# A change to a kernel

A Trainium2 kernel in raw Bass. Each change is traced through the code before it is run; then its result is given, and at the end why.

## The inputs

From the reference program:

~~~python
D_MODEL = 1024
BATCH = 1
SEQ = 512
DEPTH = 2
CHUNK = 64
EPS = 1e-6
NEG_INF = -1e30
ATTN_HEADS = 8
ATTN_KV_HEADS = 2
ATTN_GROUP = ATTN_HEADS // ATTN_KV_HEADS
ATTN_HEAD_DIM = 64
ATTN_WIDTH = ATTN_HEADS * ATTN_HEAD_DIM
ATTN_KV_WIDTH = ATTN_KV_HEADS * ATTN_HEAD_DIM
WINDOW = 128
WINDOW_CHUNKS = WINDOW // CHUNK
BAND = WINDOW_CHUNKS * CHUNK
NUM_BUCKETS = 32
MAX_DISTANCE = 128
POOL_WIDTH = D_MODEL // 2
POOL_WINDOWS = (2, 4, 8, 16)
POOL_GROUPS = len(POOL_WINDOWS)
POOL_GROUP_DIM = POOL_WIDTH // POOL_GROUPS
SSM_WIDTH = D_MODEL
SSM_HEAD_DIM = 64
SSM_HEADS = SSM_WIDTH // SSM_HEAD_DIM
SSM_GROUPS = 4
SSM_HEADS_PER_GROUP = SSM_HEADS // SSM_GROUPS
SSM_STATE = 128
SSM_CONV = 4
SSM_CHUNK = CHUNK
SSM_CONV_DIM = SSM_WIDTH + 2 * SSM_GROUPS * SSM_STATE
N_BRANCHES = 3
IN_WIDTH = sum(IN_SPLITS)
kernel_name = "hybrid_gated_streaming_block"
_drawn_inputs = setup_inputs
def setup_inputs(seed: int = 0) -> dict:
    key = jax.random.key(seed)
    ks = jax.random.split(key, 24)
    f32 = jnp.float32
    def nrm(k, shape, sc):
        return jax.random.normal(k, shape, f32) * sc
    dt0 = jnp.exp(jax.random.uniform(ks[12], (DEPTH, SSM_HEADS), f32, float(np.log(1e-3)), float(np.log(1e-1))))
    return {
        'x': nrm(ks[0], (BATCH, SEQ, D_MODEL), 1.0),
        'c': nrm(ks[1], (BATCH, D_MODEL), 1.0),
        'w_ada': nrm(ks[2], (DEPTH, D_MODEL, 3 * D_MODEL), 0.5 * D_MODEL ** -0.5),
        'b_ada': nrm(ks[3], (DEPTH, 3 * D_MODEL), 0.02),
        'norm_w': 1.0 + nrm(ks[4], (DEPTH, D_MODEL), 0.02),
        'w_in': nrm(ks[5], (DEPTH, D_MODEL, IN_WIDTH), D_MODEL ** -0.5),
        'rel_bias': nrm(ks[6], (NUM_BUCKETS, ATTN_HEADS), 0.5),
        'attn_sinks': nrm(ks[7], (DEPTH, ATTN_HEADS), 1.0),
        'pool_w': nrm(ks[8], (DEPTH, POOL_GROUPS, POOL_GROUP_DIM, POOL_GROUP_DIM), POOL_GROUP_DIM ** -0.5),
        'pool_scale': 1.0 + nrm(ks[9], (DEPTH, POOL_WIDTH), 0.1),
        'conv_w': nrm(ks[10], (DEPTH, SSM_CONV, SSM_CONV_DIM), SSM_CONV ** -0.5),
        'conv_b': nrm(ks[11], (DEPTH, SSM_CONV_DIM), 0.02),
        'dt_bias': dt0 + jnp.log(-jnp.expm1(-dt0)),
        'a_log': jnp.log(jax.random.uniform(ks[13], (DEPTH, SSM_HEADS), f32, 1.0, 16.0)),
        'd_skip': 1.0 + nrm(ks[14], (DEPTH, SSM_HEADS), 0.1),
        'ssm_norm_w': 1.0 + nrm(ks[15], (DEPTH, SSM_WIDTH), 0.02),
        'w_pa': nrm(ks[16], (DEPTH, ATTN_WIDTH, D_MODEL), ATTN_WIDTH ** -0.5),
        'w_pb': nrm(ks[17], (DEPTH, POOL_WIDTH, D_MODEL), POOL_WIDTH ** -0.5),
        'w_pc': nrm(ks[18], (DEPTH, SSM_WIDTH, D_MODEL), SSM_WIDTH ** -0.5),
        'w_out': nrm(ks[19], (DEPTH, D_MODEL, D_MODEL), D_MODEL ** -0.5),
        'final_norm_w': 1.0 + nrm(ks[20], (D_MODEL,), 0.02),
    }
def setup_inputs(seed=0):
    import zlib
    import numpy as np
    out = dict(_drawn_inputs(seed))
    spreads = {}
    factors = {'norm_w': 6.944,
     'rel_bias': 4.758,
     'attn_sinks': 8.0,
     'pool_scale': 4.02,
     'conv_b': 64.0,
     'd_skip': 200.0,
     'ssm_norm_w': 192.149,
     'final_norm_w': 27.304,
     'a_log': 2.864}
    for name, (base, spread) in spreads.items():
        noise = np.random.default_rng([zlib.crc32(name.encode()), seed]).standard_normal(out[name].shape)
        drawn = base * np.exp(spread * noise) if base else spread * noise
        out[name] = __import__('jax').numpy.asarray(drawn.astype(out[name].dtype))
    for name, factor in factors.items():
        out[name] = (out[name] * factor).astype(out[name].dtype)
    return out
~~~

## The kernel

This version passes the check below. Parts that the changes do not touch are left out, as marked.

~~~python
from contextlib import ExitStack
import numpy as np
import concourse.bass as bass
from concourse import mybir
F32 = mybir.dt.float32
F32R = mybir.dt.float32r
ALU = mybir.AluOpType
ACT = mybir.ActivationFunctionType
AX_X = mybir.AxisListType.X
ds = bass.ds
P = 128
SEQ, D, DEPTH = 512, 1024, 2
CHUNK = 64
PAIR = 2 * CHUNK
PAIRS = SEQ // PAIR
KT = D // P
EPS = 1e-6
HEADS, KV, HD = 8, 2, 64
# ... lines 19 to 23 left out
BT_ = PW // P
SH, SG, SP_, SN = 16, 4, 64, 128
HPG = SH // SG
CONV = 4
CONV_DIM = D + 2 * SG * SN
CT = CONV_DIM // P
COL_Q, COL_K, COL_V, COL_GA = 0, 512, 640, 768
COL_U, COL_GP, COL_Z, COL_XBC = 1280, 1792, 2304, 3328
COL_DT = COL_XBC + CONV_DIM
COL_GL = COL_DT + SH
U_QKV, U_GA, U_Z, U_XBC, U_MIX, U_B, U_C, U_OUT, COUPLES = 0, 3, 5, 9, 17, 29, 37, 45, 49
MIX = 3
V_BADA, V_NORM, V_PSC, V_CB, V_CW, V_SNW = 0, 24, 32, 36, 52, 116
# ... lines 37 to 42 stand in the diff
PADD0 = tuple(sum(max(n - 1, 0) for n in OWN[:q]) for q in range(QUARTERS + 1))
# ... lines 44 to 50 left out
    half = BUCKETS // 2
# ... lines 52 to 62 left out
        self.eng, self.sem, self.n = eng, sem, 0
    def link(self, ins):
        ins.then_inc(self.sem, 1)
        self.n += 1
        self.eng.wait_ge(self.sem, self.n)
def build(nc, x, c, w_ada, b_ada, norm_w, w_in, rel_bias, attn_sinks, pool_w, pool_scale, conv_w, conv_b, dt_bias,
          a_log, d_skip, ssm_norm_w, w_pa, w_pb, w_pc, w_out, final_norm_w, onehot, inv_count, band, out):
    w_in_t = w_in.rearrange("l (k p) n -> l p k n", p=P)
# ... lines 71 to 78 left out
    with ExitStack() as ctx:
        def sb(name, shape, dt=F32):
            return ctx.enter_context(nc.sbuf_tensor(name, shape, dt))
        def sem(name):
            return ctx.enter_context(nc.semaphore(name))
        def sem2(name):
            return [sem(f"{name}{b}") for b in range(2)]
        xT = sb("xT", [P, KT, SEQ])
        h_hi = sb("h_hi", [P, KT, SEQ], F32R)
        h_lo = sb("h_lo", [P, KT, SEQ], F32R)
# ... lines 89 to 91 left out
        w_hi = sb("w_hi", [P, 2, KT, P], F32R)
        w_lo = sb("w_lo", [P, 2, KT, P], F32R)
        xbc = sb("xbc", [P, CT, SEQ])
        zs = sb("zs", [P, KT, SEQ])
        big = sb("big", [P, 10 * SEQ + 16])
        tmp = sb("tmp", [P, 5 * 1024 + 512])
        misc = sb("misc", [P, 2, SEQ])
        poolw = sb("poolw", [P, BT_, P])
        ident = sb("ident", [P, P])
        ones = sb("ones", [P, 1])
        seg0 = sb("seg0", [P, SH // 2 * P])
        cols = sb("cols", [P, DEPTH, V_ROWS])
        gmul = sb("gmul", [P, KT])
        fcol = sb("fcol", [P, 2 * KT])
        mod = sb("mod", [P, DEPTH, 2 * KT])
# ... lines 107 to 111 left out
        eps = sb("eps", [P, 1])
        sm = sb("sm", [P, 5, HEADS])
# ... lines 114 to 123 left out
        step_rows = nc.dram_tensor("step_rows", [PAIRS, SH, PAIR], F32).ap()
        exp_rows = nc.dram_tensor("exp_rows", [PAIRS, SH, PAIR], F32).ap()
# ... lines 126 to 133 left out
        h_tmp = [t[:, i * 512:(i + 1) * 512] for t in (buf_w, buf_r) for i in range(2)]
        sum_sq = buf_b
        g_log, g_inv, g_tmp = buf_r[:, 0:512], buf_x[:, 0:512], buf_x[:, 512:1024]
        main = [ctx.enter_context(nc.psum_tensor(f"main{b}", [P, SEQ], F32)) for b in range(2)]
        psA = ctx.enter_context(nc.psum_tensor("psA", [P, 1024], F32))
        psB = ctx.enter_context(nc.psum_tensor("psB", [P, 1024], F32))
        psC = ctx.enter_context(nc.psum_tensor("psC", [P, 1024], F32))
        psA_halves = psA[:, 0:512], psA[:, 512:1024]
        psC0, psC1 = psC[:, 0:512], psC[:, 512:1024]
        s_raw, s_split = sem2("raw_loaded"), sem2("w_split")
# ... lines 144 to 150 stand in the diff
        s_c0, s_const = sem("consts_filled"), sem("consts_done")
# ... lines 152 to 164 left out
        s_sq, s_sum, s_stat = sem("square_done"), sem("squares_added"), sem("stat_product")
        s_glog, s_gseed, s_gread = sem("group_log"), sem("group_seed"), sem("group_mean_read")
        rms = tuple(sem(f"rms_{n}") for n in ("mean", "root", "done", "spread"))
        s_h32, s_hhi, s_h = sem("h_f32"), sem("h_hi_done"), sem("h_ready")
# ... lines 169 to 185 left out
        s_yn, s_y = sem("y_norm_product"), sem("y_normed")
# ... lines 187 to 190 left out
        s_fn, s_fT, s_out = sem("final_scaled"), sem("final_transposed"), sem("out_written")
        s_fc = [sem(f"final_copied{t}") for t in range(PAIRS)]
        s_dve, s_act = sem("dve_chain"), sem("act_chain")
        block = ctx.enter_context(nc.Block())
        def at(buf, i):
            if isinstance(i, int):
                return buf[:, i]
            return buf[:, ds(i, 1)].rearrange("p a n -> p (a n)")
# ... lines 199 to 202 left out
        q_mean, q_root, q_inv, q_tmp = sm[:, 2, 0:4], sm[:, 2, 4:8], sm[:, 3, 0:4], sm[:, 3, 4:8]
        def heads_of(buf, h, n):
            return buf.rearrange("p (h n) -> p h n", h=h, n=n)
        stage_x = xbc[:, 0:8, :].rearrange("p a b -> p (a b)").rearrange("p (t n) -> p t n", n=D)
# ... lines 207 to 216 left out
        scaled = [buf_b, buf_x[:, 0:512], buf_x[:, 512:1024]]
        quarter_ps = [main[1]] + [psB[:, 512:1024]] * (QUARTERS - 1)
        wide_hi, wide_lo = ([t[:, 2 * i:2 * i + 2, :].rearrange("p a (k n) -> p (a k) n", n=P) for i in range(4)]
                            for t in (y_hi, y_lo))
# ... lines 221 to 229 stand in the diff
            if (l, u) == (0, 0):
                return couple_raw[0][:, :, b * P:(b + 1) * P], w_hi[:, b], w_lo[:, b]
            return raw[:, b], w_hi[:, b], w_lo[:, b]
# ... lines 233 to 244 stand in the diff
        @block.sync
        def _(sp):
# ... lines 247 to 264 left out
            def ada_slab(half, k, n):
                cols_ = w_ada_t[1, k, :, 0:2 * D].rearrange("p (w n) -> p w n", n=D)
                sp.dma_start(half_slab[n % 4].rearrange("p (w n) -> p w n", n=SEQ),
                             cols_[:, :, half * SEQ:(half + 1) * SEQ]).then_inc(s_ada[n % 4], 16)
            def load(l, u, b, w, col, kt=KT):
                if (l, u) == (0, U_GA):
# ... lines 271 to 277 stand in the diff
                for u in range(U_GA):
                    sp.dma_start(couple_raw[u][:, cut, :], w_in_t[0, :, cut, u * 2 * P:(u + 1) * 2 * P]
                                 ).then_inc(s_rawx[u][half], 16)
            for t in range(PAIRS):
                sp.dma_start(stage_x[:, t, :], x_t[:, t, :]).then_inc(s_xrow[t], 16)
# ... lines 283 to 296 left out
            def section(l, first, n, w, col, after_two=None):
                for j in range(0, n // 2):
                    for b in range(2):
                        load(l, first + j, b, w, (j * 2 + b) * P + col)
                        if first == U_Z:
                            if (j, b) == (2, 0):
                                after_two()
                            sp.wait_ge(s_gsu[b], l * (KT // 2) + j)
                            sp.dma_start(gate_slab[b], w_ada_t[l:l + 1, ds(j * 2 + b, 1), :, 2 * D:3 * D]
                                         .rearrange("a k p n -> (a k p) n")).then_inc(s_gsl[b], 16)
            for l in range(DEPTH):
                if l > 0:
                    sp.wait_ge(s_yo, l * (PAIRS - 1))
                sp.dma_start(dtraw.rearrange("p (k n) -> p k n", n=SH),
# ... lines 311 to 317 stand in the diff
                    sp.dma_start(band.rearrange("h (q r) -> h q r", r=BANDW),
# ... lines 319 to 341 left out
                def decay_rows(p):
                    for half in range(2):
                        first = step_rows.offset + (p * SH + half * SH // 2) * PAIR
                        sp.dma_start(decay[half], bass.AP(tensor=step_rows.tensor, offset=first,
                                                          ap=[[0, P], [1, SH // 2 * PAIR]])).then_inc(s_srow[half], 16)
                for p in range(0, PAIRS):
                    u = p * MIX + U_MIX
# ... lines 349 to 359 stand in the diff
                        sp.wait_ge(s_yd, l * PAIRS + p + 1)
                        decay_rows(p + 1)
                        load(l, u + MIX, 1, w_in_t, (p + 1) * P + COL_GP)
                        sp.wait_ge(s_yu, l * PAIRS + p + 1)
                        for e in range(2):
                            first = exp_rows.offset + ((p + 1) * SH + e) * PAIR
# ... lines 366 to 375 left out
                for m in range(0, KT):
                    load(l, m + U_B, 0, w_in_t, m * P + (COL_GL + D))
                    load(l, m + U_B, 1, w_pb_t, m * P, BT_)
                    next_slab(l, 0, m)
# ... lines 380 to 385 stand in the diff
                cut = slice(half * 512, (half + 1) * 512)
                sp.wait_ge(s_fc[0], half + 1)
                sp.dma_start(out_t[:, 0, cut], stage_x[:, 0, cut]).then_inc(s_out, 16)
            for t in range(1, PAIRS):
                sp.wait_ge(s_fc[t], 1)
# ... lines 391 to 393 left out
        def _(pool):
# ... lines 395 to 401 left out
            nc.gpsimd.affine_select(out=ident[:, :], in_=ident[:, :], compare_op=ALU.not_equal, fill=1.0,
                                    base=0, pattern=[[-1, P]], channel_multiplier=1).then_inc(s_ident, 1)
            nc.gpsimd.memset(ones[:, :], 1.0)
            alone(nc.gpsimd.memset(seg0[:, :], NEG_INF))
            for h in range(SH // 2):
                cut = seg0[:, h * P:(h + 1) * P]
                alone(nc.gpsimd.affine_select(out=cut, in_=cut, compare_op=ALU.not_equal, fill=0.0, base=0,
                                              pattern=[[-1, P]], channel_multiplier=1))
            pool.sem_inc(s_const, 1)
# ... lines 411 to 419 stand in the diff
            def section(l, first, n, kt1=KT):
                for j in range(0, n):
                    split(l, first + j, 0)
                    split(l, first + j, 1, kt1)
# ... lines 424 to 429 left out
            for l in range(DEPTH):
                if l == 0:
# ... lines 432 to 435 left out
                    for u, b in WIDE:
# ... lines 437 to 443 stand in the diff
                pool.wait_ge(s_dtw, l * 16 + 16)
# ... lines 445 to 450 left out
                for p in range(0, PAIRS):
# ... lines 452 to 457 left out
                    pool.wait_ge(s_ysq, l * PAIRS + p + 1)
# ... lines 459 to 480 stand in the diff
                if (k0, b) == (0, 0):
                    pe.wait_ge(s_evac[b], l * COUPLES + u)
                for k in range(k0, k1):
                    pe.wait_ge(s_split[b], part_count(l, u, k // BT_, b))
# ... lines 485 to 488 left out
                if k1 == KT:
                    last.then_inc(s_tile[b], 1)
                elif b == 0:
# ... lines 492 to 514 stand in the diff
            pe.wait_ge(s_crow, 16)
            nc.tensor.transpose(main[0][:, 0:KT], stage_e[0:KT, :], ident[0:KT, 0:KT]).then_inc(s_cT, 1)
            pe.wait_ge(s_const, 1)
            def x_rows(t):
                ps = psA if t % 2 == 0 else psB
# ... lines 520 to 540 left out
            def half_sums(half, j0=0, j1=KT):
                pe.wait_ge(s_adau, ADA0 + (half + 1) * KT)
                for j in range(j0, j1):
                    last = mm(psB[:, half * SEQ + j:half * SEQ + j + 1], ada_acc[half][:, j * P:(j + 1) * P],
                              ones[:, 0:1])
                if j1 == KT:
                    last.then_inc(s_adam, 1)
# ... lines 548 to 666 left out
            for l in range(DEPTH):
                if l == 0:
# ... lines 669 to 691 stand in the diff
                for k in range(KT):
                    mm(psC0[0:3 * SH, :], dt_w[:, k, :], h_hi[:, k, :], k == 0, False)
                    last = mm(psC0[0:3 * SH, :], dt_w[:, k, :], h_lo[:, k, :], False, k == KT - 1)
# ... lines 695 to 752 left out
                for k0, k1 in ((0, KT - 2), (KT - 2, KT)):
                    for b in range(2):
# ... lines 755 to 779 stand in the diff
                return nc.scalar.activation(o, i, func, **kw)
            def w_hi_half(l, u, b, half, kt=KT, free=None):
                raw_b, hi_b, _ = w_bufs(l, u, b)
                if free is not None:
                    act.wait_ge(*free)
                elif not is_wide(l, u):
                    act.wait_ge(s_tile[b], 1 if (l, u) == (0, 3) else l * COUPLES + u)
# ... lines 787 to 810 stand in the diff
                               (V_SNW, ssm_norm_w)):
                n = src.shape[1] // P
# ... lines 813 to 825 left out
            def x_out():
# ... lines 827 to 831 left out
# ... lines 832 to 840 stand in the diff
# ... lines 841 to 844 left out
                    f(scaled[2 - k % 2] if k else scaled[0], quarter_slab[q % 2][:, k], ACT.Copy, scale=fcol[:, k:k + 1]).then_inc(s_prod, 1)
# ... lines 846 to 866 left out
            for i, (u, b) in enumerate(WIDE):
                act.wait_ge(s_tile[b], u + 1)
                f(qkv[:, i], wide_ps[i], ACT.Copy).then_inc(s_evac[b], 1)
                if i < 2:
                    w_hi_part(0, U_GA, b)
            act.wait_ge(s_tile[1], U_GA)
            f(qkv[:, 5], main[1][:, :], ACT.Copy).then_inc(s_evac[1], 1)
# ... lines 874 to 890 stand in the diff
                            evac(u, b, qkv[:, 2 * u + b], ACT.Copy)
                act.wait_ge(s_evac[0], l * COUPLES + 3)
# ... lines 893 to 1007 left out
                def merged_hi(k):
                    act.wait_ge(s_acc, l * 2 * KT + k + (KT + 1))
                    f(at(h_hi, k), at(merged, k), ACT.Copy).then_inc(s_mh, 1)
                for k in range(0, KT - 1):
                    merged_hi(k)
                w_hi_part(l, U_OUT, 1)
# ... lines 1014 to 1028 stand in the diff
            tt, ts_, stt = nc.vector.tensor_tensor, nc.vector.tensor_scalar, nc.vector.scalar_tensor_tensor
            def add_squares(j, b, base):
# ... lines 1031 to 1048 stand in the diff
                    part = quarter_slab[q % 2][:, k]
                    done = ADAQ0[q] + n
                    if q > 0 and k == KT - 1:
                        dve.wait_ge(s_padd, PADD0[q + 1])
                        dve.wait_ge(s_adau, done)
# ... lines 1054 to 1070 left out
            def modulation(l, sums, k0, k1):
                n = k1 - k0
                shift, scale = sums[:, 0:n], sums[:, n:2 * n]
# ... lines 1074 to 1077 left out
            def half_mod(l, half):
                dve.wait_ge(s_adam, QUARTERS + half + 1)
                modulation(l, psB[:, half * SEQ:half * SEQ + KT], half * BT_, (half + 1) * BT_)
# ... lines 1081 to 1094 stand in the diff
                nc.vector.tensor_copy(xT[:, :, t * P:(t + 1) * P], ps[:, :].rearrange("p (k n) -> p k n", n=P)
# ... lines 1096 to 1124 left out
            ch.link(ts_(hpar[:, 3, :], hpar[:, 3, :], -1.0, None, ALU.mult))
# ... lines 1126 to 1139 stand in the diff
                dve.wait_ge(s_dtp, l + 1)
                ch.link(ts_(v, psC0[0:SH, :], hpar[:, 0, l:l + 1], None, ALU.add))
                tt(v, v, psC0[2 * SH:3 * SH, :], ALU.add).then_inc(s_dtx, 1)
                dve.wait_ge(s_dte, l + 1)
                ts_(u_, e_, 1.0, None, ALU.add).then_inc(s_dtu, 1)
# ... lines 1145 to 1358 left out
                merged_lo(KT - 1)
                ch.link(nc.vector.memset(sum_sq, 0.0))
                for j in range(0, KT // 2):
# ... lines 1362 to 1385 stand in the diff
    import concourse.bacc as bacc
# ... lines 1387 to 1401 left out
~~~

## The check

Each version is built for the chip and then run in the instruction-level simulator with its race detector on. The run must end, and the outputs must be finite and agree with the reference within bounds. A version can fail by a data race, a semaphore race, a deadlock, NaN or inf, wrong values, a read of memory that it has not written, or a refusal by the build. The simulator fills memory that was never written with NaN and refuses most reads of bytes that still belong to an earlier tile. The race detector takes semaphore waits and drains, with what follows from them, as order. Queue order serves between TensorE's matmuls and transposes, except in the row-tile case below; on another engine it does not order a compute instruction's write after an earlier compute instruction's read, whatever the distance. It also counts as data races, when nothing orders them, two engines on one PSUM bank and 32-partition quadrant, reads included; two matmuls from different row tiles of one tiling mode into one bank and quadrant; and two Pool instructions in which different Q7 cores both read or both write the same 16 partitions, the cores being counted from each operand's start partition. A wait on an engine's compute instruction covers its earlier compute instructions. Most reads of SBUF or PSUM bytes last written under another tensor's name are refused, padding included.

## Change 1, to the kernel above

~~~diff
--- before.py
+++ after.py
@@ -37,6 +37,7 @@
 V_ROWS = 124
 WIDE = [(0, 0), (0, 1), (1, 0), (1, 1), (2, 0)]
 QUARTERS = 4
+HALF = SEQ // 2
 OWN = (0, 3, 4, 3)
 BY_PE = (2, 3)
 PROD0 = tuple(sum(OWN[:q]) for q in range(QUARTERS))
@@ -144,7 +145,9 @@
         s_rawx = [[sem(f"raw_wide_loaded{u}{half}") for half in range(2)] for u in range(3)]
         s_hi = sem2("w_hi_done")
         s_tile, s_evac = sem2("tile_product"), sem2("tile_evacuated")
-        s_first, s_head = sem("first_rows_of_out_tile"), sem("first_rows_of_first_couple")
+        s_first, s_half = sem("first_rows_of_out_tile"), sem("first_tokens_of_last_tile")
+        s_xh, s_sqh, s_fnh = (sem(f"first_tokens_{n}") for n in ("updated", "squared", "scaled"))
+        s_hiw, s_splitw, s_tilew = sem("wide_hi_done"), sem("wide_split"), sem("wide_tiles_product")
         s_dtw, s_dth, s_dts = sem("dtw_loaded"), sem("dtw_hi_done"), sem("dtw_split")
         s_pw, s_bias = sem("poolw_loaded"), sem("bias_loaded")
         s_ident = sem("ident_done")
@@ -221,9 +224,20 @@
         couple_raw = [raw[:, :, :, :].rearrange("p b k n -> p (b k n)").rearrange("p (k n) -> p k n", n=2 * P)] + [
             xbc[:, KT + 4 * i:KT + 4 * i + 4, :].rearrange("p a (k n) -> p (a k) n", n=2 * P) for i in range(2)]
         wide_ps = [main[0][:, :], main[1][:, :], psA[:, 0:512], psA[:, 512:1024], psB[:, 0:512]]
+        def tokens(half):
+            return slice(half * HALF, (half + 1) * HALF)
+        def h_count(l, k, half=0):
+            return l * (1 + half) * KT + k + 1
+        def is_pre(l, u):
+            return l == 1 and u < 2
+        def halves_before(l, u):
+            return (l * COUPLES + u) * 2 - (4 if l == 1 else 0)
         def is_wide(l, u):
             return l == 0 and u in (1, 2)
         def w_bufs(l, u, b):
+            if is_pre(l, u):
+                i = 2 * u + b
+                return couple_raw[u + 1][:, :, b * P:(b + 1) * P], wide_hi[i], wide_lo[i]
             if is_wide(l, u):
                 i = 2 * u + b - 2
                 return couple_raw[u][:, :, b * P:(b + 1) * P], wide_hi[i], wide_lo[i]
@@ -233,12 +247,12 @@
         def part_count(l, u, half, b):
             if l == 0 and u < U_GA:
                 return u + 1 + (3 - b) * half if (u, b) != (2, 1) else 5 + half
-            return (l * COUPLES + u) * 2 + half + 1
+            return halves_before(l, u) + half + 1
         def wait_raw(eng, l, u, b, half):
             if l == 0 and u < U_GA:
                 eng.wait_ge(s_rawx[u][half], 16)
             else:
-                eng.wait_ge(s_raw[b], (l * COUPLES + u - 2) * 16)
+                eng.wait_ge(s_raw[b], (l * COUPLES + u - 2 - 2 * l) * 16)
         gate_slab = [xbc[:, 2 * i:2 * i + 2, :].rearrange("p a b -> p (a b)") for i in range(2)]
         gate_acc = xbc[:, 4:6, :].rearrange("p a b -> p (a b)")
         N_ROWS, N_SMALL = 6 + 1, 3 + 1 + 2 + 1
@@ -271,7 +285,7 @@
                     for e in range(2):
                         sp.wait_ge(s_split[e], part_count(0, 0, 1, e))
                 else:
-                    sp.wait_ge(s_split[b], (l * COUPLES + u) * 2)
+                    sp.wait_ge(s_split[b], halves_before(l, u))
                 sp.dma_start(raw[:, b, 0:kt, :], w[l, :, 0:kt, col:col + P]).then_inc(s_raw[b], 16)
             def wide(half):
                 cut = slice(half * BT_, (half + 1) * BT_)
@@ -311,7 +325,7 @@
                              w_in_t[l:l + 1, :, :, COL_DT:COL_DT + SH]
                              .rearrange("a p k n -> (a p) k n")).then_inc(s_dtw, 16)
                 if l > 0:
-                    section(l, U_QKV, 6, w_in_t, COL_Q)
+                    section(l, 2, 2, w_in_t, COL_Q + 4 * P)
                 section(l, U_GA, BT_, w_in_t, COL_GA)
                 if l == 0:
                     sp.wait_ge(s_bndc, 1)
@@ -349,11 +363,13 @@
                     if p == 0:
                         load(l, u, 0, w_in_t, p * P + COL_U)
                         load(l, u, 1, w_in_t, p * P + COL_GP)
+                        load(l, u + 1, 0, w_in_t, COL_GL)
                         sp.wait_ge(s_rows_out, (l + 1) * 32)
                         sp.wait_ge(s_ya, (l + 1) * PAIRS)
                         decay_rows(0)
                     for m in range(2):
-                        load(l, u + 1 + m, 0, w_in_t, (p * 2 + m) * P + COL_GL)
+                        if p + m > 0:
+                            load(l, u + 1 + m, 0, w_in_t, (p * 2 + m) * P + COL_GL)
                         load(l, u + 1 + m, 1, w_pa_t, (p * 2 + m) * P, BT_)
                     if p < PAIRS - 1:
                         load(l, u + MIX, 0, w_in_t, (p + 1) * P + COL_U)
@@ -380,6 +396,13 @@
                 for m in range(0, KT):
                     load(l, m + U_C, 0, w_in_t, m * P + (COL_GL + 2 * D))
                     load(l, m + U_C, 1, w_pc_t, m * P)
+                    if l == 0 and m in (2, 3):
+                        u = m - 2
+                        sp.wait_ge(s_y, PAIRS)
+                        for half in range(2):
+                            cut = slice(half * BT_, (half + 1) * BT_)
+                            sp.dma_start(couple_raw[u + 1][:, cut, :], w_in_t[1, :, cut, u * 2 * P:(u + 1) * 2 * P]
+                                         ).then_inc(s_rawx[u][half], 16)
                     next_slab(l, 1, m)
                 section(l, U_OUT, KT, w_out_t, 0)
             for half in range(2):
@@ -411,9 +434,17 @@
             def split_half(l, u, b, half, kt=KT):
                 raw_b, hi_b, lo_b = w_bufs(l, u, b)
                 cut = slice(half * BT_, (half + 1) * BT_)
-                pool.wait_ge(s_hi[b], part_count(l, u, half, b) if kt == KT else (l * COUPLES + u) * 2 + 2)
+                pool.wait_ge(s_hi[b], part_count(l, u, half, b) if kt == KT else halves_before(l, u) + 2)
                 nc.gpsimd.tensor_tensor(lo_b[:, cut, :], raw_b[:, cut, :], hi_b[:, cut, :].bitcast(F32), ALU.subtract
                                         ).then_inc(s_split[b], 2 * BT_ // kt)
+            def split_pre(u):
+                for b in range(2):
+                    raw_b, hi_b, lo_b = w_bufs(1, u, b)
+                    for half in range(2):
+                        cut = slice(half * BT_, (half + 1) * BT_)
+                        pool.wait_ge(s_hiw, 4 * u + 2 * b + half + 1)
+                        nc.gpsimd.tensor_tensor(lo_b[:, cut, :], raw_b[:, cut, :], hi_b[:, cut, :].bitcast(F32),
+                                                ALU.subtract).then_inc(s_splitw, 1)
             def split(l, u, b, kt=KT):
                 for half in range(kt // BT_):
                     split_half(l, u, b, half, kt)
@@ -437,7 +468,7 @@
                         split_half(l, u, b, 1)
                     add_products(3)
                     split(l, 2, 1)
-                for u in range(U_GA if l == 0 else 0, U_GA + 1):
+                for u in range(U_GA if l == 0 else 2, U_GA + 1):
                     split(l, u, 0)
                     split(l, u, 1)
                 pool.wait_ge(s_tile[0], l * COUPLES + 2)
@@ -459,22 +490,30 @@
                     sq = buf_x.rearrange("p (g t n) -> p g t n", t=2, n=PAIR)
                     nc.gpsimd.tensor_tensor(sq[:, :, 0], sq[:, :, 0], sq[:, :, 1], ALU.add).then_inc(s_ysum, 1)
                 section(l, U_B, KT, BT_)
-                section(l, U_C, COUPLES - U_C)
+                section(l, U_C, U_OUT + 2 - U_C)
+                if l == 0:
+                    split_pre(0)
+                section(l, U_OUT + 2, 1)
+                if l == 0:
+                    split_pre(1)
+                section(l, U_OUT + 3, 1)
         @block.tensor
         def _(pe):
             def mm(o, a, b_, start=True, stop=True):
                 return nc.tensor.matmul(o, a, b_, start=start, stop=stop)
             def tile(l, u, b, rhs_hi, rhs_lo, k0=0, kt=KT, ready=None):
                 _, hi_b, lo_b = w_bufs(l, u, b)
-                pe.wait_ge(s_evac[b], 1 if is_wide(l, u) else l * COUPLES + (0 if u == 1 else u))
+                ps = main[b] if (l, u) != (1, 2) else (psB[:, 0:512], psB[:, 512:1024])[b]
+                if (l, u) != (1, 2):
+                    pe.wait_ge(s_evac[b], 1 if is_wide(l, u) else l * COUPLES + u)
                 for k in range(kt):
                     if k % BT_ == 0:
-                        pe.wait_ge(s_split[b], (l * COUPLES + u) * 2 + (k + BT_) * 2 // kt)
+                        pe.wait_ge(s_split[b], halves_before(l, u) + (k + BT_) * 2 // kt)
                     if ready is not None:
                         pe.wait_ge(ready, l * KT + k + 1)
-                    mm(main[b][:, :], hi_b[:, k, :], rhs_hi[:, k0 + k, :], k == 0, False)
-                    mm(main[b][:, :], hi_b[:, k, :], rhs_lo[:, k0 + k, :], False, False)
-                    last = mm(main[b][:, :], lo_b[:, k, :], rhs_hi[:, k0 + k, :], False, k == kt - 1)
+                    mm(ps[:, :], hi_b[:, k, :], rhs_hi[:, k0 + k, :], k == 0, False)
+                    mm(ps[:, :], hi_b[:, k, :], rhs_lo[:, k0 + k, :], False, False)
+                    last = mm(ps[:, :], lo_b[:, k, :], rhs_hi[:, k0 + k, :], False, k == kt - 1)
                 last.then_inc(s_tile[b], 1)
             def out_part(l, b, k0, k1):
                 u, ps = U_OUT, (main[0][:, :], psB[:, 0:512])[b]
@@ -492,23 +531,42 @@
                     last.then_inc(s_first, 1)
             def h_tile(l, u, b, ready=None):
                 tile(l, u, b, h_hi, h_lo, ready=ready)
-            def to_rows(k):
-                pe.wait_ge(s_fn, k + 1)
-                for t, ps in enumerate((psA, psB, psC)):
-                    last = nc.tensor.transpose(ps[:, k * P:(k + 1) * P], zs[:, k, t * P:(t + 1) * P], ident[:, :])
-                if k == KT - 1:
-                    last.then_inc(s_fT, 1)
-            def sum_squares(l, ps):
+            def last_rows(l, half, k0, k1):
+                u = COUPLES - 1
+                if half == 0 and k0 == 0:
+                    pe.wait_ge(s_evac[1], l * COUPLES + u)
+                if half == 1 and k0 == 0:
+                    pe.wait_ge(s_evac[0], (l + 1) * COUPLES)
+                ps, tok = main[1 - half][:, tokens(half)], tokens(half)
+                for k in range(k0, k1):
+                    pe.wait_ge(s_split[1], part_count(l, u, k // BT_, 1))
+                    mm(ps, w_hi[:, 1, k, :], h_hi[:, k, tok], k == 0, False)
+                    mm(ps, w_hi[:, 1, k, :], h_lo[:, k, tok], False, False)
+                    last = mm(ps, w_lo[:, 1, k, :], h_hi[:, k, tok], False, k == KT - 1)
+                if k1 == KT:
+                    last.then_inc(s_tile[1] if half else s_half, 1)
+            def to_rows(k, ts=range(PAIRS - 1), ready=None, done=None):
+                pe.wait_ge(*(ready or (s_fn, k + 1)))
+                for t in ts:
+                    last = nc.tensor.transpose((psA, psB, psC)[t][:, k * P:(k + 1) * P], zs[:, k, t * P:(t + 1) * P],
+                                               ident[:, :])
+                if done is not None:
+                    last.then_inc(done, 1)
+            def sum_squares(l, half, ps):
+                ts = range(2 * half, 2 * half + 2)
                 pe.wait_ge(s_sum, (l + 1) * (KT - 1))
-                for t in range(PAIRS):
-                    mm(ps[:, t:t + 1], sum_sq[:, t * P:(t + 1) * P], ones[:, 0:1], t == 0, False)
-                pe.wait_ge(s_sq, (l + 1) * KT)
-                for t in range(PAIRS):
-                    last = mm(ps[:, t:t + 1], misc[:, 1, t * P:(t + 1) * P], ones[:, 0:1], False, t == PAIRS - 1)
+                for t in ts:
+                    mm(ps[:, t:t + 1], sum_sq[:, t * P:(t + 1) * P], ones[:, 0:1], t == ts[0], False)
+                if half == 0:
+                    pe.wait_ge(s_sqh, l + 1)
+                else:
+                    pe.wait_ge(s_sq, (l + 1) * KT)
+                for t in ts:
+                    last = mm(ps[:, t:t + 1], misc[:, 1, t * P:(t + 1) * P], ones[:, 0:1], False, t == ts[-1])
                 last.then_inc(s_stat, 1)
-            def spread(ps, sems, n):
+            def spread(ps, sems, n, ts=range(PAIRS)):
                 pe.wait_ge(sems[2], n)
-                for t in range(4):
+                for t in ts:
                     last = mm(ps[:, t * P:(t + 1) * P], q_inv[:, t:t + 1].broadcast_to([P, P]), ident[:, :])
                 last.then_inc(sems[3], 1)
             pe.wait_ge(s_ident, 1)
@@ -669,23 +727,28 @@
                     h_tile(l, 2, 1)
                 else:
                     for b in range(2):
-                        pe.wait_ge(s_split[b], l * COUPLES * 2 + 2)
                         pe.wait_ge(s_evac[b], l * COUPLES)
-                    for k in range(KT):
-                        pe.wait_ge(s_hhi, l * KT + k + 1)
-                        for b in range(2):
-                            mm(psA_halves[b], w_hi[:, b, k, :], h_hi[:, k, :], k == 0, False)
-                            mm(psA_halves[b], w_lo[:, b, k, :], h_hi[:, k, :], False, False)
-                        pe.wait_ge(s_h, l * KT + k + 1)
-                        for b in range(2):
-                            last = mm(psA_halves[b], w_hi[:, b, k, :], h_lo[:, k, :], False, k == KT - 1)
-                            if k == KT - 1:
-                                last.then_inc(s_tile[b], 1)
-                        if k == 0:
-                            half_sums(1)
-                        if k == BT_ - 1:
-                            last.then_inc(s_head, 1)
-                for u in range(U_GA if l == 0 else 1, U_GA + 1):
+                    four = [(0, 0, psA[:, 0:512]), (0, 1, psA[:, 512:1024]), (1, 0, main[0]), (1, 1, main[1])]
+                    for half in range(2):
+                        tok = tokens(half)
+                        for k in range(KT):
+                            pe.wait_ge(s_hhi, h_count(l, k, half))
+                            for u, b, ps in four:
+                                pe.wait_ge(s_splitw, 4 * u + 2 * b + k // BT_ + 1)
+                                _, hi_b, lo_b = w_bufs(l, u, b)
+                                mm(ps[:, tok], hi_b[:, k, :], h_hi[:, k, tok], k == 0, False)
+                                mm(ps[:, tok], lo_b[:, k, :], h_hi[:, k, tok], False, False)
+                            pe.wait_ge(s_h, h_count(l, k, half))
+                            for u, b, ps in four:
+                                last = mm(ps[:, tok], w_bufs(l, u, b)[1][:, k, :], h_lo[:, k, tok], False, k == KT - 1)
+                                if (half, k) == (1, KT - 1):
+                                    last.then_inc(s_tile[b], 1)
+                            if (half, k) == (0, 0):
+                                half_sums(1, BT_, KT)
+                                sum_squares(l - 1, 1, psC1)
+                            if (half, k) == (0, BT_):
+                                spread(psC1, rms, 2 * l + 1, range(2, PAIRS))
+                for u in range(U_GA if l == 0 else 2, U_GA + 1):
                     h_tile(l, u, 0)
                     h_tile(l, u, 1)
                 pe.wait_ge(s_dts, l + 1)
@@ -755,25 +818,42 @@
                         out_part(l, b, k0, k1)
                 for u in range(U_OUT + 1, COUPLES):
                     for b in range(2):
+                        if (u, b) == (COUPLES - 1, 1):
+                            break
                         h_tile(l, u, b)
                         if l == DEPTH - 1:
                             pe.wait_ge(s_evac[1], l * COUPLES + U_OUT + 1)
                             to_rows(2 * (u - U_OUT) + b - 2)
                 if l + 1 < DEPTH:
-                    half_sums(0, 0, BT_)
-                    sum_squares(l, psC0)
-                    half_sums(0, BT_, KT)
-                    spread(psC0, rms, l + 2)
+                    half_sums(0)
+                    last_rows(l, 0, 0, KT)
+                    last_rows(l, 1, 0, BT_)
+                    sum_squares(l, 0, psC1)
+                    last_rows(l, 1, BT_, KT)
+                    spread(psC0, rms, 2 * l + 2, range(2))
+                    half_sums(1, 0, BT_)
+                    pe.wait_ge(rms[0], 2 * l + 2)
+            l, t = DEPTH - 1, PAIRS - 1
+            last_rows(l, 0, 0, KT)
+            to_rows(KT - 3)
+            last_rows(l, 1, 0, BT_)
             to_rows(KT - 2)
-            pe.wait_ge(s_evac[0], DEPTH * COUPLES)
-            sum_squares(DEPTH - 1, main[0])
-            to_rows(KT - 1)
-            pe.wait_ge(rms[0], DEPTH + 1)
-            t = PAIRS - 1
-            for k in range(KT):
-                last = nc.tensor.transpose(main[k // BT_][:, k % BT_ * P:(k % BT_ + 1) * P],
-                                           zs[:, k, t * P:(t + 1) * P], ident[:, :])
-            last.then_inc(s_fT, 1)
+            pe.wait_ge(s_xh, l + 1)
+            sum_squares(l, 0, main[1])
+            to_rows(KT - 1, range(2), (s_fnh, 1), s_fT)
+            last_rows(l, 1, BT_, KT)
+            def last_block(k0):
+                for k in range(k0, k0 + BT_):
+                    last = nc.tensor.transpose(main[k0 // BT_][:, (k - k0) * P:(k - k0 + 1) * P],
+                                               zs[:, k, t * P:(t + 1) * P], ident[:, :])
+                return last
+            pe.wait_ge(s_evac[1], DEPTH * COUPLES)
+            last_block(0)
+            pe.wait_ge(rms[0], 2 * l + 2)
+            sum_squares(l, 1, main[1])
+            to_rows(KT - 1, range(2, 3), None, s_fT)
+            pe.wait_ge(rms[0], 2 * l + 3)
+            last_block(BT_).then_inc(s_fT, 1)
         @block.scalar
         def _(act):
             def f(o, i, func, **kw):
@@ -787,24 +867,34 @@
                 wait_raw(act, l, u, b, half)
                 k = half * BT_
                 f(hi_b[:, k:k + BT_, :], raw_b[:, k:k + BT_, :], ACT.Copy).then_inc(s_hi[b], 2 * BT_ // kt)
+            def pre_hi(u):
+                act.wait_ge(s_tile[1], U_OUT)
+                for b in range(2):
+                    raw_b, hi_b, _ = w_bufs(1, u, b)
+                    for half in range(2):
+                        act.wait_ge(s_rawx[u][half], 32)
+                        k = half * BT_
+                        f(hi_b[:, k:k + BT_, :], raw_b[:, k:k + BT_, :], ACT.Copy).then_inc(s_hiw, 1)
             def w_hi_part(l, u, b, kt=KT):
                 for half in range(kt // BT_):
                     w_hi_half(l, u, b, half, kt)
-            def squares(j, base, l=None, updated=None):
+            def square(l, k, updated):
+                act.wait_ge(*updated)
+                act.wait_ge(s_sum, l * (KT - 1) + k // 2 * 2)
+                f(misc[:, k % 2, :], at(xT, k), ACT.Square, scale=D ** -0.5).then_inc(s_sq, 1)
+            def squares(l, j):
                 for b in range(2):
-                    if l is None and b == 1 and base == 0:
-                        w_hi_part(1, 0, 0)
-                    if l is not None:
-                        for half in range(1 if j + b == 0 else 0, 2):
-                            w_hi_half(l, j + (U_OUT + 1), b, half)
-                    if l is None and b == 1:
-                        f(sm[:, 4, 0:1], eps[:, 0:1], ACT.Sqrt)
-                    act.wait_ge(s_evac[b], updated)
-                    act.wait_ge(s_sum, base // KT * (KT - 1) + j * 2)
-                    f(misc[:, b, :], at(xT, j * 2 + b), ACT.Square, scale=D ** -0.5).then_inc(s_sq, 1)
-            def seed(sems, n):
+                    for half in range(1 if j + b == 0 else 0, 2):
+                        w_hi_half(l, j + (U_OUT + 1), b, half)
+                    square(l, j * 2 + b, (s_evac[b], l * COUPLES + j + (U_OUT + 1)))
+            def square_last(l, half):
+                act.wait_ge(*((s_evac[1], (l + 1) * COUPLES) if half else (s_xh, l + 1)))
+                act.wait_ge(s_sum, l * (KT - 1) + KT - 2)
+                f(misc[:, 1, tokens(half)], xT[:, KT - 1, tokens(half)], ACT.Square, scale=D ** -0.5
+                  ).then_inc(s_sq if half else s_sqh, 1)
+            def seed(sems, n, cut=slice(0, PAIRS)):
                 act.wait_ge(sems[0], n)
-                f(q_root, q_mean, ACT.Sqrt).then_inc(sems[1], 1)
+                f(q_root[:, cut], q_mean[:, cut], ACT.Sqrt).then_inc(sems[1], 1)
             act.wait_ge(s_cT, 1)
             f(fcol[:, 0:KT], main[0][:, 0:KT], ACT.Silu).then_inc(s_cact, 1)
             for first, src in ((V_BADA, b_ada), (V_NORM, norm_w), (V_PSC, pool_scale), (V_CB, conv_b),
@@ -832,9 +922,9 @@
                 f(cols[:, :, :], main[0][:, 0:2 * P].rearrange("p (l n) -> p l n", l=DEPTH)[:, :, 0:V_ROWS], ACT.Copy
                   ).then_inc(s_cols, 1)
                 f(fcol[:, KT:2 * KT], main[0][:, 2 * P + KT:2 * P + 2 * KT], ACT.Copy).then_inc(s_cols, 1)
-            def h_high(l, k):
-                act.wait_ge(s_h32, l * KT + k + 1)
-                f(h_hi[:, k], h_tmp[k % 4], ACT.Identity, bias=mod[:, l, k:k + 1]).then_inc(s_hhi, 1)
+            def h_high(l, k, half=0, tok=slice(0, SEQ)):
+                act.wait_ge(s_h32, h_count(l, k, half))
+                f(h_hi[:, k, tok], h_tmp[k % 4][:, tok], ACT.Identity, bias=mod[:, l, k:k + 1]).then_inc(s_hhi, 1)
             def products(q):
                 for k in range(OWN[q]):
                     act.wait_ge(s_ada[q % 2 * 4 + k // 2], (q // 2 + 1) * 32)
@@ -874,17 +964,20 @@
             for l in range(DEPTH):
                 lcol = cols[:, l]
                 if l > 0:
-                    w_hi_part(l, 0, 1)
-                    for k in range(KT):
-                        h_high(l, k)
-                        if k == KT - 2:
-                            for b in range(2):
-                                w_hi_half(l, 1, b, 0, free=(s_head, l))
+                    for half in range(2):
+                        for k in range(KT):
+                            h_high(l, k, half, tokens(half))
+                            if (half, k) == (0, BT_):
+                                seed(rms, 2 * l + 1, slice(2, PAIRS))
+                        for b in range(2):
+                            w_hi_half(l, 2, b, half, free=(s_tile[b], l * COUPLES))
                 def evac(u, b, dst, func, kt=KT):
-                    for half in range(1 if u == 0 else 0, kt // BT_):
-                        w_hi_half(l, u + 1, b, half, kt)
+                    for half in range(kt // BT_):
+                        if u > 1:
+                            w_hi_half(l, u + 1, b, half, kt)
                     act.wait_ge(s_tile[b], l * COUPLES + u + 1)
-                    f(dst, psA_halves[b] if u == 0 else main[b][:, :], func).then_inc(s_evac[b], 1)
+                    src = psA_halves[b] if (l, u) == (1, 0) else psB[:, b * 512:(b + 1) * 512] if (l, u) == (1, 2) else main[b][:, :]
+                    f(dst, src, func).then_inc(s_evac[b], 1)
                 if l > 0:
                     for u in range(U_GA):
                         for b in range(2):
@@ -1014,15 +1107,26 @@
                 w_hi_half(l, U_OUT + 1, 0, 0, free=(s_first, l + 1))
                 merged_hi(KT - 1)
                 for j in range(0, KT // 2 - 1):
-                    squares(j, l * KT, l, l * COUPLES + j + (U_OUT + 1))
-                squares(KT // 2 - 1, l * KT, None, (l + 1) * COUPLES)
-                seed(rms, l + 2)
-            act.wait_ge(rms[2], DEPTH + 1)
+                    squares(l, j)
+                    if l == 0 and j < 2:
+                        pre_hi(j)
+                f(sm[:, 4, 0:1], eps[:, 0:1], ACT.Sqrt)
+                square(l, KT - 2, (s_evac[0], (l + 1) * COUPLES))
+                square_last(l, 0)
+                seed(rms, 2 * l + 2, slice(0, 2))
+                if l + 1 < DEPTH:
+                    square_last(l, 1)
+            def rows_out(t, ps, cut):
+                f(stage_x[:, t, cut], ps[:, cut], ACT.Copy, scale=q_inv[:, t:t + 1]).then_inc(s_fc[t], 1)
+            act.wait_ge(rms[2], 2 * DEPTH)
             act.wait_ge(s_fT, 1)
-            for half in range(2):
-                cut = slice(half * 512, (half + 1) * 512)
-                f(stage_x[:, 0, cut], psA[:, cut], ACT.Copy, scale=q_inv[:, 0:1]).then_inc(s_fc[0], 1)
-            f(stage_x[:, 2, :], psC[:, :], ACT.Copy, scale=q_inv[:, 2:3]).then_inc(s_fc[2], 1)
+            rows_out(0, psA, slice(0, 512))
+            square_last(DEPTH - 1, 1)
+            rows_out(0, psA, slice(512, 1024))
+            seed(rms, 2 * DEPTH + 1, slice(2, PAIRS))
+            act.wait_ge(rms[2], 2 * DEPTH + 1)
+            act.wait_ge(s_fT, 2)
+            rows_out(2, psC, slice(0, 1024))
         @block.vector
         def _(dve):
             ch = Chain(dve, s_dve)
@@ -1031,18 +1135,16 @@
                 dve.wait_ge(s_sq, base + j * 2 + (b + 1))
                 tt(sum_sq, sum_sq, misc[:, b, :], ALU.add).then_inc(s_sum, 1)
                 dve.wait_ge(s_sum, base // KT * (KT - 1) + j * 2 + (b + 1))
-            def mean_square(sems, summed, count, ps):
+            def mean_square(sems, summed, count, ps, cut=slice(0, PAIRS)):
                 dve.wait_ge(summed, count)
-                ts_(q_mean, ps[:, 0:4], EPS, None, ALU.add).then_inc(sems[0], 1)
-            def root_of(sems, n, q_tmp=q_tmp):
+                ts_(q_mean[:, cut], ps[:, cut], EPS, None, ALU.add).then_inc(sems[0], 1)
+            def root_of(sems, n, cut=slice(0, PAIRS)):
+                mean, inv, t_ = q_mean[:, cut], q_inv[:, cut], q_tmp[:, cut]
                 dve.wait_ge(sems[1], n)
-                ch.link(nc.vector.reciprocal(q_inv, q_root))
-                ch.link(stt(q_tmp, q_inv, -0.5, q_inv, ALU.mult, ALU.mult))
-                ch.link(tt(q_tmp, q_tmp, q_mean, ALU.mult))
-                stt(q_inv, q_tmp, 1.5, q_inv, ALU.add, ALU.mult).then_inc(sems[2], 1)
-            def inverse_root(sems, summed, count, n, ps, q_tmp=q_tmp):
-                mean_square(sems, summed, count, ps)
-                root_of(sems, n, q_tmp)
+                ch.link(nc.vector.reciprocal(inv, q_root[:, cut]))
+                ch.link(stt(t_, inv, -0.5, inv, ALU.mult, ALU.mult))
+                ch.link(tt(t_, t_, mean, ALU.mult))
+                stt(inv, t_, 1.5, inv, ALU.add, ALU.mult).then_inc(sems[2], 1)
             def use_rows(q, ks):
                 for n, k in ks:
                     dve.wait_ge(s_ada[q % 2 * 4 + k // 2], (q // 2 + 1) * 32)
@@ -1081,14 +1183,15 @@
             def quarter_mod(q):
                 dve.wait_ge(s_adam, q + 1)
                 modulation(0, quarter_ps[q][:, q * QUARTERS:(q + 1) * QUARTERS], 2 * q, 2 * q + 2)
-            def h_32(l, k):
+            def h_32(l, k, half=0, tok=slice(0, SEQ), ps=psC0):
                 if k >= 4:
-                    dve.wait_ge(s_h, l * KT + k - 3)
-                stt(h_tmp[k % 4], xT[:, k], mod[:, l, KT + k:KT + k + 1], psC0, ALU.mult, ALU.mult).then_inc(s_h32, 1)
-            def h_low(l, k):
-                dve.wait_ge(s_hhi, l * KT + k + 1)
-                stt(h_lo[:, k], h_tmp[k % 4], mod[:, l, k:k + 1], h_hi[:, k].bitcast(F32), ALU.add, ALU.subtract
-                    ).then_inc(s_h, 1)
+                    dve.wait_ge(s_h, h_count(l, k - 4, half))
+                stt(h_tmp[k % 4][:, tok], xT[:, k, tok], mod[:, l, KT + k:KT + k + 1], ps[:, tok], ALU.mult, ALU.mult
+                    ).then_inc(s_h32, 1)
+            def h_low(l, k, half=0, tok=slice(0, SEQ)):
+                dve.wait_ge(s_hhi, h_count(l, k, half))
+                stt(h_lo[:, k, tok], h_tmp[k % 4][:, tok], mod[:, l, k:k + 1], h_hi[:, k, tok].bitcast(F32), ALU.add,
+                    ALU.subtract).then_inc(s_h, 1)
             def x_copy(t):
                 ps = psA if t % 2 == 0 else psB
                 dve.wait_ge(s_xT, t + 1)
@@ -1126,14 +1229,20 @@
             for l in range(DEPTH):
                 lcol, gskip = cols[:, l], dskip[:, l]
                 if l > 0:
-                    dve.wait_ge(rms[3], l + 1)
-                    for k in range(KT):
-                        if k == BT_:
-                            half_mod(l, 1)
-                        h_32(l, k)
-                        if k > 0:
-                            h_low(l, k - 1)
-                    h_low(l, KT - 1)
+                    for half in range(2):
+                        tok, ps = tokens(half), (psC0, psC1)[half]
+                        dve.wait_ge(rms[3], 2 * l + half)
+                        for k in range(KT):
+                            if (half, k) == (0, BT_):
+                                half_mod(l, 1)
+                            h_32(l, k, half, tok, ps)
+                            if (half, k) == (0, BT_):
+                                mean_square(rms, s_stat, 2 * l, psC1, slice(2, PAIRS))
+                            if (half, k) == (0, BT_ + 2):
+                                root_of(rms, 2 * l + 1, slice(2, PAIRS))
+                            if k > 0:
+                                h_low(l, k - 1, half, tok)
+                        h_low(l, KT - 1, half, tok)
                 v, d2 = buf_d[0:SH, 0:512], buf_d[0:SH, 512:1024]
                 e_, u_ = buf_w[0:SH, 0:512], buf_w[0:SH, 512:1024]
                 ln, acum = buf_r[0:SH, 0:512], buf_r[0:SH, 512:1024]
@@ -1362,24 +1471,47 @@
                     for b in range(2):
                         dve.wait_ge(s_tile[b], l * COUPLES + j + (U_OUT + 1))
                         k = j * 2 + b
+                        if k == KT - 1:
+                            break
                         stt(at(xT, k), psB[:, 0:512] if k == 1 else main[b][:, :], gmul[:, k:k + 1], at(xT, k), ALU.mult, ALU.add
                             ).then_inc(s_evac[b], 1)
                         if l == DEPTH - 1:
                             dve.wait_ge(s_evac[b], l * COUPLES + j + (U_OUT + 1))
                             ts_(zs[:, k, :], xT[:, k], fcol[:, KT + k:KT + k + 1], None, ALU.mult).then_inc(s_fn, 1)
-                        if k < KT - 1:
-                            add_squares(j, b, l * KT)
+                        add_squares(j, b, l * KT)
                 if l + 1 < DEPTH:
-                    inverse_root(rms, s_stat, l + 1, l + 2, psC0, psC0[:, 8:12])
                     half_mod(l + 1, 0)
-            inverse_root(rms, s_stat, DEPTH, DEPTH + 1, main[0])
-            dve.wait_ge(rms[2], DEPTH + 1)
+                k = KT - 1
+                def last_update(half):
+                    tok = tokens(half)
+                    done = (s_evac[1], (l + 1) * COUPLES) if half else (s_xh, l + 1)
+                    if half == 0:
+                        dve.wait_ge(s_half, l + 1)
+                    else:
+                        dve.wait_ge(s_tile[1], (l + 1) * COUPLES)
+                    stt(xT[:, k, tok], main[1 - half][:, tok], gmul[:, k:k + 1], xT[:, k, tok], ALU.mult, ALU.add
+                        ).then_inc(done[0], 1)
+                    if l == DEPTH - 1:
+                        dve.wait_ge(*done)
+                        ts_(zs[:, k, tok], xT[:, k, tok], fcol[:, KT + k:KT + k + 1], None, ALU.mult
+                            ).then_inc(s_fn if half else s_fnh, 1)
+                last_update(0)
+                mean_square(rms, s_stat, 2 * l + 1, psC1 if l + 1 < DEPTH else main[1], slice(0, 2))
+                root_of(rms, 2 * l + 2, slice(0, 2))
+                last_update(1)
+            def rows_out(t, ps, cut, src):
+                return ts_(stage_x[:, t, cut], ps[:, src], q_inv[:, t:t + 1], None, ALU.mult)
+            first, second = slice(0, 512), slice(512, 1024)
+            dve.wait_ge(rms[2], 2 * DEPTH)
             dve.wait_ge(s_fT, 1)
-            ts_(stage_x[:, 1, :], psB[:, :], q_inv[:, 1:2], None, ALU.mult).then_inc(s_fc[1], 1)
-            dve.wait_ge(s_fT, 2)
-            for half in range(2):
-                last = ts_(stage_x[:, 3, half * 512:(half + 1) * 512], main[half][:, :], q_inv[:, 3:4], None, ALU.mult)
-            last.then_inc(s_fc[3], 1)
+            rows_out(1, psB, first, first)
+            mean_square(rms, s_stat, 2 * DEPTH, main[1], slice(2, PAIRS))
+            rows_out(1, psB, second, second).then_inc(s_fc[1], 1)
+            root_of(rms, 2 * DEPTH + 1, slice(2, PAIRS))
+            dve.wait_ge(rms[2], 2 * DEPTH + 1)
+            dve.wait_ge(s_fT, 3)
+            rows_out(3, main[0], first, slice(0, 512))
+            rows_out(3, main[1], second, slice(0, 512)).then_inc(s_fc[3], 1)
 _INS = ["x", "c", "w_ada", "b_ada", "norm_w", "w_in", "rel_bias", "attn_sinks", "pool_w", "pool_scale", "conv_w",
         "conv_b", "dt_bias", "a_log", "d_skip", "ssm_norm_w", "w_pa", "w_pb", "w_pc", "w_out", "final_norm_w"]
 def kernel(**inputs):
~~~

### Trace

1. The hunks, in diff order.
- Constants: `HALF` = 256.
- Semaphores: `s_head` goes; `s_half`, `s_xh`, `s_sqh`, `s_fnh`, `s_hiw`, `s_splitw`, `s_tilew` come.
- Helpers: `tokens`, `h_count`, `is_pre`, `halves_before`; `w_bufs` gives layer 1 couples 0 and 1 `couple_raw[1..2]` (xbc tiles 8 to 15) and `wide_hi`/`wide_lo` (y_hi, y_lo).
- `part_count`, `wait_raw`, `load`: counts shift by the two couples that skip `raw`.
- sync: the layer 1 QKV section shrinks to couple 2; one `load` moves ahead of `decay_rows(0)`; the prefetch goes into `s_rawx`.
- Pool: `split_pre` between U_OUT splits; layer 1 starts at couple 2.
- PE: `tile` uses psB for (1,2); new `last_rows`; `to_rows`, `sum_squares`, `spread` by halves; four tiles at once at layer 1's start; a new tail.
- ACT: `pre_hi`, `square`, `square_last`, `seed` cuts, halved `h_high`, evac sources, final rows.
- DVE: halved `h_32`/`h_low`, cut `mean_square`/`root_of`, out loop with `break`, `last_update`, final rows.

2. Raw-buffer counts. Layer 0 loads couples 3 to 48 through `raw`, 46 per b. The first layer 1 load is couple 2, the 47th; `wait_raw` asks for 49+2-2-2 = 47 times 16. Its reuse wait is `halves_before(1, 2)` = 51*2-4 = 98, layer 0's total on `s_split[b]`. Both agree. The section call has n = 2, so j = 0 and columns COL_Q + 4P and + 5P, the V tile pair of couple 2.

3. Prefetch. Is y_hi still read when `pre_hi` writes it? `act.wait_ge(s_tile[1], U_OUT)` needs 45 tiles of b = 1, so the last p_c tile has been multiplied. `split_pre` writes y_lo only after `s_hiw`. `s_rawx[u][half]` stands at 16 from layer 0 and at 32 after the prefetch, as awaited. The raw tiles are loaded after `s_y` >= 4, after the last y of the layer. Readers of xbc in the omitted parts cannot be seen; the printed lines show no conflict.

4. Moved load on sync. Couple U_MIX+1, b = 0 now precedes the waits on `s_rows_out` and `s_ya`. Its wait is `s_split[0]` >= halves before couple 18, which needs Pool to have split couple 17, whose load is the one just issued. `if p + m > 0` prevents a second load. Counts remain one per couple.

5. rms counts. Means go 1 (first norm), 2 (layer 0, half 0), 3 (layer 1 start, half 1 of layer 0's output), 4, 5. `seed` is called with 2, 3, 4, 5; `root_of` likewise. `spread` waits for 2 and 3, and DVE waits `rms[3]` >= 2 and 3. `s_stat` is awaited at 1, 2, 3, 4, one per `sum_squares`. These agree.

6. The last output tile, layer 0. PE leaves the couple loop at (48, 1) by `break`, having done (48, 0). `s_tile[0]` is 49 and `s_tile[1]` is 48, since each couple gives one increment per b and couple 48's b = 1 has not given its own. Then come, in queue order:
- `half_sums(0)`;
- `last_rows(0, 0, 0, 8)`, main[1][:, 0:256], wait `s_evac[1]` >= 48, ending in `s_half` = 1;
- `last_rows(0, 1, 0, 4)`, main[0][:, 256:512], wait `s_evac[0]` >= 49, no increment because k1 is 4;
- `sum_squares(0, 0, psC1)`, with `pe.wait_ge(s_sum, 7)` and `pe.wait_ge(s_sqh, 1)`;
- `last_rows(0, 1, 4, 8)`, whose `last.then_inc(s_tile[1] if half else s_half, 1)` is the 49th on `s_tile[1]`.

7. Who supplies `s_sqh` = 1? ACT's `square_last(0, 0)`, after `act.wait_ge(s_xh, 1)`. `s_xh` is incremented only by `done[0]` in DVE's `last_update(0)`, which itself waits only on `s_half` >= 1. Does DVE reach it?

8. DVE's out loop: `for j in range(0, KT // 2)`, `for b in range(2)`, first statement `dve.wait_ge(s_tile[b], l * COUPLES + j + (U_OUT + 1))`. First trip j = 0, b = 0: 46. Middle trip j = 2, b = 0: 48, couple 47. Trip j = 3, b = 0: `s_tile[0]` >= 49, met; k = 6 is updated, `s_evac[0]` = 49 and, after its square, `s_sum` = 7. Trip j = 3, b = 1: `s_tile[1]` >= 49 is awaited before `k = j * 2 + b` and before `if k == KT - 1: break`. The break skips the update but not the wait.

9. The circle: DVE holds at `s_tile[1]` >= 49. That increment sits on PE behind `pe.wait_ge(s_sqh, 1)`. ACT holds at `s_xh` >= 1. That increment sits on DVE behind its held wait. Could another line lift `s_tile[1]` to 49? Printed increments are in `tile`, in `out_part` at k1 == KT, in `last_rows` half 1, and in layer 1's four tiles, which come later on PE. In the passing code the same number 49 marked the finished last tile before k = 7 was updated, and ACT's evac counts u + 1 per couple confirm one increment each. Thus 48 is the value here. Engine streams run in order past a sequencer wait, so none can go around.

10. Could an earlier stop or race occur? `half_sums(0)` waits on `s_adau` for products already requested in the U_B phase. Its column writes to psB[:, 0:512] follow couple 45's evacuation, because (47, 1) waits `s_evac[1]` >= 47. `last_rows` half 0 writes main[1] after DVE's read of couple 47, while k = 6 is read from main[0], another bank. `last_rows` half 1 waits for that main[0] read. ACT's `pre_hi` calls at j = 0, 1 need only data prefetched in the U_C phase; Pool's `split_pre(0)` follows couple 46's splits and `split_pre(1)` follows couple 47's, while ACT supplies their inputs in the same order. No circle there.

11. Remaining places, briefly. Layer 1's four tiles wait for both `s_evac[b]` >= 49 and lie in psA and main; tile (1,2) uses psB after the columns of both halves have been read. In the tail, `sum_squares(1, 0, main[1])` follows `s_xh` >= 2, `last_block(0)` follows `s_evac[1]` >= 98, `last_block(BT_)` follows `rms[0]` >= 5, and `s_fT` reaches 1, 2, 3 as awaited. Layer 1's out loop would hold on the same wait, at 98.

12. Weighing: the counts of steps 2 to 5 and 10 hold, and the accesses of step 11 are ordered. The circle of steps 6 to 9 is met in layer 0 and does not depend on timing. The forecast is that PE, ACT and DVE stop for ever at the end of layer 0, before any output is written.

Verdict before the run: it deadlocks (chance of passing: 3 in 100).

### Result

The version deadlocked.

~~~text
DeadlockException: Deadlock detected!
simulate(): machine quiescent with 48 timeline(s) still parked — deadlock:
  core 0 I-10644: parked on SemWait { wait: SyncWait { sync_type: semaphore, id: 113, ant_name: Some("tile_product1"), wait_mode: sem_ge_imm, wait_value: Some(49), wait_reg: None }, receive_overhead_ns: 11 }
  core 0 I-1101: parked on SemWait { wait: SyncWait { sync_type: semaphore, id: 110, ant_name: Some("w_hi_done0"), wait_mode: sem_ge_imm, wait_value: Some(99), wait_reg: None }, receive_overhead_ns: 35 }
  core 0 I-416: parked on SemWait { wait: SyncWait { sync_type: semaphore, id: 102, ant_name: Some("w_split0"), wait_mode: sem_ge_imm, wait_value: Some(100), wait_reg: None }, receive_overhead_ns: 0 }
[cut]
~~~

## Trying a fix

Steps 8 and 9 found it: I-10644, `tile_product1` at 49, is DVE's held wait. I-1101 (`w_hi_done0` 99, Pool) and I-416 (`w_split0` 100, sync) queue behind; the rest is cut. Testing `KT - 1` before waiting leaves completion to `last_update(1)`; only this loop has the slip.

~~~diff
--- before.py
+++ after.py
@@ -1470,8 +1470,8 @@
                 for j in range(0, KT // 2):
                     for b in range(2):
-                        dve.wait_ge(s_tile[b], l * COUPLES + j + (U_OUT + 1))
                         k = j * 2 + b
                         if k == KT - 1:
                             break
+                        dve.wait_ge(s_tile[b], l * COUPLES + j + (U_OUT + 1))
                         stt(at(xT, k), psB[:, 0:512] if k == 1 else main[b][:, :], gmul[:, k:k + 1], at(xT, k), ALU.mult, ALU.add
                             ).then_inc(s_evac[b], 1)
~~~

DVE now reaches `last_update(0)` after `s_half`, raises `s_xh`, and ACT can raise `s_sqh`; PE then finishes tile 49. Layer 1 takes the same path at 98. `last_update(1)` still waits before reading `main[0]`. The counts of `rms`, `s_stat` and `s_fT` agree. The remaining risk is what the deadlock hid: left-out users of `xbc`, `y_hi` and `y_lo` during the prefetch, or a race in the new tail. Chance of passing: 80 in 100.

The patched version passed the check.

The run confirms that the moved wait ends the deadlock, that layer 1 gets past the same place, and that no race or buffer conflict stood behind it in this check; the patched version was not run on a chip. The patch cures the fault and adds no order: k = 7 keeps its two waits in `last_update`, and the early start on the first tokens stays. No other printed place needs mending.

## Why change 1 failed

The rule comes from the code: an in-order stream cannot pass a wait whose increment needs that stream's later work. The old kernel updated k = 7 only after its whole tile was done, so the wait was right there. A chip would hang too, since this is an unsatisfiable set of semaphore waits, which the Trainium skill's page on debugging hangs lists as a cause of kernel hangs; not run.

The trace in hindsight. The forecast was right, and by the true cause. Step 8 decided it by noting that the break skips the update but not the wait; steps 6, 7 and 9 closed the circle. One side remark is false: step 2 calls the columns COL_Q + 4P and + 5P the V tile pair, but COL_K is 512 and COL_V is 640, so they are the K tile and the V tile; the counts there are unaffected. Step 3 rested partly on omitted readers of `xbc`. The patched version settles for this check the doubts of steps 3, 10 and 11 about buffers, banks and the tail, since it differs from the failing one only in the placement of that wait. The trace named no second fault, and the run showed none.

To carry over. When the last trip of a loop is split off so that its first part can start early, check each wait left above the `break`: it may stay only if its increment does not need, through any engine, work that this stream does after the `break`. Here the wait left there asked for the whole tile, which needed `last_update(0)`.
